# A change to a kernel

A Trainium2 kernel in raw Bass. Each change is traced through the code before it is run; then its result is given, and at the end why.

## The inputs

From the reference program:

~~~python
D_MODEL = 1024
BATCH = 1
SEQ = 2048
DEPTH = 2
DEC_BATCH = 1
DEC_SEQ = 32
PAST_LEN = 1024
CHUNK = 64
N_HEADS = 16
HEAD_DIM = 64
N_KV_HEADS = 4
GQA_GROUP = N_HEADS // N_KV_HEADS
ATTN_WIDTH = N_HEADS * HEAD_DIM
KV_WIDTH = N_KV_HEADS * HEAD_DIM
WINDOW = 128
WINDOW_CHUNKS = WINDOW // CHUNK
POOL_WIDTH = D_MODEL
POOL_WINDOWS = (2, 4, 8, 16)
N_POOL_GROUPS = len(POOL_WINDOWS)
POOL_GROUP_WIDTH = POOL_WIDTH // N_POOL_GROUPS
POOL_HIST = max(POOL_WINDOWS) - 1
N_POOL_LAYERS = (DEPTH + 1) // 2
N_ATTN_LAYERS = DEPTH // 2
NORM_EPS = 1e-6
MASK_VALUE = -1e30
kernel_name = "chunk_streaming_pool_swa_hybrid_step"
_drawn_inputs = setup_inputs
def setup_inputs(seed: int = 0) -> dict:
    key = jax.random.key(seed)
    ks = jax.random.split(key, 18)
    nrm = jax.random.normal
    f32 = jnp.float32
    return {
        "x_prompt": nrm(ks[0], (BATCH, SEQ, D_MODEL), f32),
        "x_sample": nrm(ks[1], (DEC_BATCH, DEC_SEQ, D_MODEL), f32),
        "c_prompt": nrm(ks[2], (BATCH, D_MODEL), f32),
        "c_sample": nrm(ks[3], (DEC_BATCH, D_MODEL), f32),
        "cache_pool": nrm(ks[4], (N_POOL_LAYERS, DEC_BATCH, POOL_HIST, POOL_WIDTH), f32),
        "cache_k": nrm(ks[5], (N_ATTN_LAYERS, DEC_BATCH, min(WINDOW, PAST_LEN), N_KV_HEADS, HEAD_DIM), f32),
        "cache_v": nrm(ks[6], (N_ATTN_LAYERS, DEC_BATCH, min(WINDOW, PAST_LEN), N_KV_HEADS, HEAD_DIM), f32),
        "norm_g": 1.0 + 0.1 * nrm(ks[7], (DEPTH, D_MODEL), f32),
        "ada_w": 0.5 * D_MODEL ** -0.5 * nrm(ks[8], (DEPTH, D_MODEL, 3 * D_MODEL), f32),
        "ada_b": 0.02 * nrm(ks[9], (DEPTH, 3 * D_MODEL), f32),
        "pool_w_in": D_MODEL ** -0.5 * nrm(ks[10], (N_POOL_LAYERS, D_MODEL, 2 * POOL_WIDTH), f32),
        "pool_w_grp": POOL_GROUP_WIDTH ** -0.5 * nrm(ks[11], (N_POOL_LAYERS, N_POOL_GROUPS, POOL_GROUP_WIDTH, POOL_GROUP_WIDTH), f32),
        "pool_scale": 1.0 + 0.1 * nrm(ks[12], (N_POOL_LAYERS, POOL_WIDTH), f32),
        "pool_w_out": POOL_WIDTH ** -0.5 * nrm(ks[13], (N_POOL_LAYERS, POOL_WIDTH, D_MODEL), f32),
        "attn_w_in": D_MODEL ** -0.5 * nrm(ks[14], (N_ATTN_LAYERS, D_MODEL, 2 * ATTN_WIDTH + 2 * KV_WIDTH), f32),
        "attn_sinks": nrm(ks[15], (N_ATTN_LAYERS, N_HEADS), f32),
        "attn_w_out": ATTN_WIDTH ** -0.5 * nrm(ks[16], (N_ATTN_LAYERS, ATTN_WIDTH, D_MODEL), f32),
        "final_g": 1.0 + 0.1 * nrm(ks[17], (D_MODEL,), f32),
    }
def setup_inputs(seed=0):
    import zlib
    import numpy as np
    out = dict(_drawn_inputs(seed))
    spreads = {}
    factors = {'cache_pool': 2.731, 'pool_scale': 3.215, 'attn_sinks': 8.0}
    for name, (base, spread) in spreads.items():
        noise = np.random.default_rng([zlib.crc32(name.encode()), seed]).standard_normal(out[name].shape)
        drawn = base * np.exp(spread * noise) if base else spread * noise
        out[name] = __import__('jax').numpy.asarray(drawn.astype(out[name].dtype))
    for name, factor in factors.items():
        out[name] = (out[name] * factor).astype(out[name].dtype)
    return out
~~~

## The kernel

This version passes the check below. Parts that the changes do not touch are left out, as marked.

~~~python
from contextlib import ExitStack
import concourse.bass as bass
from concourse import mybir
F32 = mybir.dt.float32
F32R = mybir.dt.float32r
I32 = mybir.dt.int32
ALU = mybir.AluOpType
ACT = mybir.ActivationFunctionType
AX_X = mybir.AxisListType.X
P = 128
D_MODEL = 1024
KT = D_MODEL // P
SEQ = 2048
PART = 512
PARTS = SEQ // PART
SAMPLE = 32
COLS = PART + SAMPLE
TILES = PART // P
GROUPS = 4
WINDOWS = (2, 4, 8, 16)
HIST = 16
HEADS = 16
HEAD_DIM = 64
WINDOW = 128
EPS = 1e-6
BIG = 1e33
RING = 4
AHEAD = 2
LOWEST = -3e38
U_PROMPT = 2 * HIST
U_SAMPLE = U_PROMPT + PART + 2 * HIST
U_COLS = U_SAMPLE + SAMPLE
S_COLS = HIST + PART + HIST + SAMPLE
K_CACHE = WINDOW + PART
K_NEW = K_CACHE + WINDOW
K_COLS = K_NEW + SAMPLE
R_ADA_B, R_NORM, R_FINAL, R_POOL, R_C, R_ALL = 0, 48, 64, 72, 80, 96
def slope(h):
    return 2.0 ** (-8.0 * (h + 1) / HEADS)
def spans(c0, w):
    out = []
    if c0 < PART:
        out.append((c0, min(w, PART - c0), 0))
    if c0 + w > PART:
        s = max(c0, PART)
        out.append((s, c0 + w - s, 1))
    return out
class Schedule:
    def __init__(self):
        self.tiles, self.units, self.items, self.steps = [], [], [], []
        self.last_unit = {}
        for l in range(2):
            for n in range(3 * KT):
                self.tiles.append(("ada", l, n))
        for j in range(AHEAD):
            self.steps.append(("W", j))
        for l in range(2):
            for n in range(3 * KT):
                j = 3 * KT * l + n
                self.steps.append(("W", j + AHEAD))
                self.steps.append(("ADA", j))
            self.steps.append(("MOD", l))
        for p in range(PARTS):
            self.part(p)
        self.steps = [s for s in self.steps if s[0] != "W" or s[1] < len(self.tiles)]
        seen = {}
        for u in self.units:
            for kind in (u["kind"], "proj" if u["kind"] in ("u", "gate", "kv", "q", "agate") else None,
                         "anygate" if u["kind"] in ("gate", "agate") else None):
                if kind:
                    u["nth_" + kind] = seen.get(kind, 0) + 1
                    seen[kind] = seen.get(kind, 0) + 1
    def unit_group(self, p, tile, kind, **more):
        s = self.steps
        j = len(self.tiles)
        self.tiles.append(tile)
        s.append(("W", j + AHEAD))
        made = []
        for b, (c0, w) in enumerate(self.blocks(p)):
            made.append(self.unit(p, j, kind, b, c0, w, **more))
        self.last_unit[j] = made[-1]
        return made
    def unit(self, p, j, kind, b, c0, w, **more):
        self.units.append(dict(u=len(self.units), p=p, j=j, kind=kind, b=b, c0=c0, w=w, **more))
        return len(self.units) - 1
    def blocks(self, p):
        return [(0, COLS // 2), (COLS // 2, COLS // 2)] if p == 0 else [(0, PART)]
    def part(self, p):
        s = self.steps
        n_tok = TILES + (p == 0)
        if p == 0:
            for t in range(2):
                s.append(("XL", p, t))
        for t in range(n_tok):
            s.append(("XT", p, t))
            if t + 2 < n_tok:
                s.append(("XL", p, t + 2))
        for k in range(KT):
            s.append(("HS", p, k))
        if p + 1 < PARTS:
# ... lines 101 to 120 left out
        for g in range(GROUPS):
# ... lines 122 to 136 left out
            j = len(self.tiles)
            self.tiles.append(("grp", g))
            s.append(("W", j + AHEAD))
            for m in range(2):
                for b, (c0, w) in enumerate(self.blocks(p)):
                    u = self.unit(p, j, "z", b, c0, w, n=2 * g + m, g=g, m=m)
                    s.append(("U", u))
                    s.extend(late)
                    late = [("E1", u)]
                    self.last_unit[j] = u
            s.extend(late)
        if p in (0, PARTS - 1):
            s.append(("PS", p))
        late = []
        for n in range(KT):
            for u in self.unit_group(p, ("pout", n), "out", n=n, layer=0):
                s.append(("U", u))
                s.append(("E1", u))
                s.extend(late)
                late = [("E2", u)]
        s.extend(late)
        norm[0], layer = 0, 1
        kinds = [(0, 1), (2, 3)] + ([(4,)] if p == 0 else [])
        queue = []
        def item(g, hp, tiles):
            a = len(self.items)
            self.items.append(dict(a=a, p=p, g=g, hp=hp, tiles=tiles, sample=tiles == (4,)))
            return a
        def tick(a):
            if a is not None:
                if self.items[a]["tiles"][0] in (0,):
# ... lines 168 to 216 left out
def trunk_kernel(nc, I, O):
    sched = Schedule()
    tiles, units, items, steps = sched.tiles, sched.units, sched.items, sched.steps
    with ExitStack() as ctx:
        def sb(name, shape, dt=F32):
            return ctx.enter_context(nc.sbuf_tensor(name, shape, dt))
        def ps(name, shape):
            return ctx.enter_context(nc.psum_tensor(name, shape, F32))
        def sem(name):
            return ctx.enter_context(nc.semaphore(name))
# ... lines 227 to 229 left out
        w_hi, w_lo = sb("w_hi", [P, RING, KT * P], F32R), sb("w_lo", [P, RING, KT * P], F32R)
        w_raw = sb("w_raw", [P, 2, KT * P])
        x_in = sb("x_in", [P, 2, D_MODEL])
        work = sb("work", [P, 2, 4 * 256])
        pt_hi, pt_lo = sb("pt_hi", [P, 1024], F32R), sb("pt_lo", [P, 1024], F32R)
        q_st = sb("q_st", [P, 4, COLS], F32R)
        kv_t = sb("kv_t", [P, WINDOW + COLS])
# ... lines 237 to 242 left out
        bias = sb("bias", [P, 4, 2 * WINDOW])
        dist = sb("dist", [P, 2 * WINDOW])
# ... lines 245 to 248 left out
        nat = sb("nat", [P, P])
        ident, ones = sb("ident", [P, P]), sb("ones", [P, P])
        prm_rows, prm = sb("prm_rows", [P, P]), sb("prm", [P, R_ALL])
        hist_rows = x_in[0:HIST - 1, 0, :]
        c_t, c_s = sb("c_t", [P, 16]), sb("c_s", [P, 16])
        c_st = sb("c_st", [P, KT, 4], F32R)
        mod = sb("mod", [P, 2, 3 * KT, 2])
        gain = sb("gain", [P, 2, KT, 2])
        shift_st = sb("shift_st", [P, 2, KT, 4], F32R)
# ... lines 258 to 267 left out
        flat = work[:, :, :].rearrange("p a b -> p (a b)")
        u_rows = [flat[:, i * U_COLS:(i + 1) * U_COLS] for i in range(2)]
        win = flat[:, 2 * U_COLS:2 * U_COLS + S_COLS]
        diag = flat[:, 0:5 * P].rearrange("p (t c) -> p t c", t=5)
        og = acc[:, 0:256]
        h_half = sq[0:HEAD_DIM, 0:PART]
        ps_u = [ps(f"ps_u{i}", [P, 512]) for i in range(3)]
        ps_s, ps_t, ps_o = ps("ps_s", [P, 2, 512]), ps("ps_t", [P, 2, 512]), ps("ps_o", [P, 512])
        s_flat = ps_s[:, :, :].rearrange("p a b -> p (a b)")
        t_flat = ps_t[:, :, :].rearrange("p a b -> p (a b)")
        const_loaded = sem("const_loaded")
        pool_const, dve_const = sem("pool_const"), sem("dve_const")
        raw_loaded = [sem("raw_loaded0"), sem("raw_loaded1")]
        w_hi_ready, w_lo_ready, ada_done = sem("w_hi_ready"), sem("w_lo_ready"), sem("ada_done")
        prm_turned, prm_ready, c_tanh, c_ready, mod_ready = (
            sem("prm_turned"), sem("prm_ready"), sem("c_tanh"), sem("c_ready"), sem("mod_ready"))
        x_loaded = [sem("x_loaded0"), sem("x_loaded1")]
# ... lines 285 to 307 left out
        y_stored = [sem("y_stored0"), sem("y_stored1")]
        dve_chain, act_chain = sem("dve_chain"), sem("act_chain")
        def tile_used(eng, j):
            if j < 6 * KT:
                eng.wait_ge(ada_done, j + 1)
            else:
                eng.wait_ge(unit_done, sched.last_unit[j] + 1)
        loads, per_slot = [], [0, 0]
        for j, t in enumerate(tiles):
            per_slot[j % 2] += 32 if t[0] == "kv" else 16
            loads.append(per_slot[j % 2])
        width = [2 * 2 * P if t[0] == "grp" else KT * P for t in tiles]
        xt = [s for s in steps if s[0] == "XT"]
        xt_at = {s[1:]: n for n, s in enumerate(xt)}
# ... lines 322 to 331 left out
        def nat_free(eng, key):
            before = sum(nat_size[k] for k in nat_order[:nat_order.index(key)])
            if before:
                eng.wait_ge(nat_stored, before)
        def norms(p, r):
            return 3 * p + r + 1
        def cols(p):
            return COLS if p == 0 else PART
        def tok_span(t):
            return (COLS - P, P - SAMPLE) if t == TILES else (t * P, 0)
        def item_blocks(it):
            out = []
            for n, t in enumerate(it["tiles"]):
                for e in range(2):
                    out.append((2 * n + e, t, e, WINDOW if (it["p"] == 0 and t == 0) else 0))
            return out
        def span_of(it):
            if it["sample"]:
                return 0, 4 * SAMPLE
            return (256 if (it["p"] == 0 and it["tiles"][0] == 0) else 0), 1024
        block = ctx.enter_context(nc.Block())
        @block.sync
        def _(sp):
            def load_tile(j):
                t = tiles[j]
                dst = w_raw[:, j % 2, :].rearrange("p (k n) -> p k n", k=KT)
                if j >= 2:
                    sp.wait_ge(w_hi_ready, j - 1)
                    sp.wait_ge(w_lo_ready, j - 1)
                s = raw_loaded[j % 2]
                if t[0] == "ada":
                    sp.dma_start(dst, I["ada_w"][t[1]].rearrange("(k p) n -> p k n", p=P)[:, :, t[2] * P:(t[2] + 1) * P]).then_inc(s, 16)
                elif t[0] == "pin":
                    sp.dma_start(dst, I["pool_w_in"][0].rearrange("(k p) n -> p k n", p=P)[:, :, t[1] * P:(t[1] + 1) * P]).then_inc(s, 16)
                elif t[0] == "grp":
                    sp.dma_start(w_raw[:, j % 2, 0:4 * P].rearrange("p (k n) -> p k n", k=2),
                                 I["pool_w_grp"][0, t[1]].rearrange("(k p) n -> p k n", p=P)).then_inc(s, 16)
                elif t[0] == "pout":
                    sp.dma_start(dst, I["pool_w_out"][0].rearrange("(k p) n -> p k n", p=P)[:, :, t[1] * P:(t[1] + 1) * P]).then_inc(s, 16)
                elif t[0] == "aout":
                    sp.dma_start(dst, I["attn_w_out"][0].rearrange("(k p) n -> p k n", p=P)[:, :, t[1] * P:(t[1] + 1) * P]).then_inc(s, 16)
                elif t[0] == "ain":
                    sp.dma_start(dst, I["attn_w_in"][0].rearrange("(k p) n -> p k n", p=P)[:, :, t[1]:t[1] + P]).then_inc(s, 16)
                else:
                    src = I["attn_w_in"][0].rearrange("(k p) n -> p k n", p=P)
                    for half, at in enumerate((1024, 1280)):
                        sp.dma_start(dst[:, :, half * 64:half * 64 + 64],
                                     src[:, :, at + 64 * t[1]:at + 64 * t[1] + 64]).then_inc(s, 16)
            for name, at in (("ada_b", R_ADA_B), ("norm_g", R_NORM), ("final_g", R_FINAL), ("pool_scale", R_POOL),
                             ("c_prompt", R_C), ("c_sample", R_C + KT)):
                a = I[name] if name != "final_g" else I[name].rearrange("(o n) -> o n", o=1)
                rows = a.rearrange("l (k p) -> (l k) p", p=P)
                sp.dma_start(prm_rows[at:at + rows.shape[0], :], rows).then_inc(const_loaded, 16)
            load_tile(0)
            load_tile(1)
            sp.dma_start(hist_rows, I["cache_pool"][0, 0]).then_inc(const_loaded, 16)
            sp.dma_start(sinks[:, :], I["attn_sinks"].to_broadcast([P, HEADS])).then_inc(const_loaded, 16)
            sp.dma_start(kv_cache[:, :, 0:64], I["cache_k"][0, 0]).then_inc(const_loaded, 16)
            sp.dma_start(kv_cache[:, :, 64:128], I["cache_v"][0, 0]).then_inc(const_loaded, 16)
            sp.dma_start(O[6][0, 0, 0:WINDOW - SAMPLE], I["cache_k"][0, 0, SAMPLE:WINDOW]).then_inc(cache_copied, 16)
            sp.dma_start(O[7][0, 0, 0:WINDOW - SAMPLE], I["cache_v"][0, 0, SAMPLE:WINDOW]).then_inc(cache_copied, 16)
            for st in steps:
                if st[0] == "W" and st[1] + 2 < len(tiles):
                    load_tile(st[1] + 2)
                elif st[0] == "XL":
                    _, p, t = st
                    n = xt_at[(p, t)]
                    if n == 0:
                        sp.wait_ge(prm_ready, 2)
                    if n >= 2:
                        sp.wait_ge(x_squared, n - 1)
                    if t == TILES:
                        sp.dma_start(x_in[P - SAMPLE:P, n % 2, :], I["x_sample"][0]).then_inc(x_loaded[n % 2], 16)
                    else:
                        r0 = p * PART + t * P
                        sp.dma_start(x_in[:, n % 2, :], I["x_prompt"][0, r0:r0 + P, :]).then_inc(x_loaded[n % 2], 16)
            sp.wait_ge(cache_copied, 32)
        @block.tensor
        def _(pe):
            free = {"s": [], "t": [], "o": []}
            def claim(bank, *readers):
                for s, v in free[bank]:
                    pe.wait_ge(s, v)
                free[bank] = list(readers)
            def split_product(out, pairs):
                n = 3 * len(pairs)
                i = 0
                for whi, wlo, xhi, xlo in pairs:
                    for w, x in ((whi, xhi), (whi, xlo), (wlo, xhi)):
                        last = nc.tensor.matmul(out, w, x, start=(i == 0), stop=(i == n - 1))
                        i += 1
                return last
# ... lines 424 to 432 left out
            pe.wait_ge(dve_const, 1)
            pe.wait_ge(c_ready, 1)
            for st in steps:
                kind = st[0]
                if kind == "ADA":
                    j = st[1]
                    l, n = tiles[j][1:]
                    if n == 0:
                        claim("os"[l], (mod_ready, l + 1))
                    out = (ps_o[:, 4 * n:4 * n + 4], s_flat[:, 4 * n:4 * n + 4])[l]
                    pe.wait_ge(w_hi_ready, j + 1)
                    pe.wait_ge(w_lo_ready, j + 1)
                    for k in range(KT):
                        for h, w in enumerate((w_hi, w_lo)):
                            last = nc.tensor.matmul(out, w[:, j % RING, k * P:(k + 1) * P], c_st[:, k, :],
                                                    start=(k == 0 and h == 0), stop=(k == KT - 1 and h == 1))
                    last.then_inc(ada_done, 1)
                elif kind == "XT":
                    _, p, t = st
# ... lines 452 to 480 left out
                elif kind == "U":
                    u = units[st[1]]
                    p, j, c0, w = u["p"], u["j"], u["c0"], u["w"]
                    if u["u"] >= 3:
                        v = units[u["u"] - 3]
                        if v["kind"] in ("u", "kv"):
                            pe.wait_ge(biased, v["nth_proj"])
# ... lines 488 to 492 left out
                            pe.wait_ge(y_ready, v["nth_z"])
                        else:
                            pe.wait_ge(x_new, v["nth_out"])
                    pe.wait_ge(w_hi_ready, j + 1)
                    pe.wait_ge(w_lo_ready, j + 1)
                    bank = ps_u[u["u"] % 3]
                    slot = j % RING
                    if u["kind"] == "z":
# ... lines 501 to 506 left out
                    else:
# ... lines 508 to 524 left out
                             xh[:, k, c0:c0 + w], xl[:, k, c0:c0 + w]) for k in range(KT)])
                        if p == 0 and u["b"] == 0 and u["kind"] != "out":
                            l = 0 if u["kind"] in ("u", "gate") else 1
                            pe.wait_ge(mod_ready, l + 1)
                            for k in range(KT):
                                for h, ww in enumerate((w_hi, w_lo)):
                                    last = nc.tensor.matmul(bank[:, 504:508], ww[:, slot, k * P:(k + 1) * P],
                                                            shift_st[:, l, k, :], start=(k == 0 and h == 0),
                                                            stop=(k == KT - 1 and h == 1))
                    last.then_inc(unit_done, 1)
                elif kind == "PS":
                    p = st[1]
                    claim("o", (state_nat, 1 if p == 0 else 2))
# ... lines 538 to 609 left out
                        for n, t in enumerate(it["tiles"]):
# ... lines 611 to 633 left out
        def _(dve):
            n_chain = [0]
            def link(ins):
                n_chain[0] += 1
                ins.then_inc(dve_chain, 1)
                dve.wait_ge(dve_chain, n_chain[0])
            V = nc.vector
# ... lines 641 to 650 left out
            link(last)
            link(V.reciprocal(inv_n[:, :, :], inv_n[:, :, :]))
            dve.wait_ge(pool_const, 3)
            link(V.tensor_copy(dist[:, :], flat[:, 0:2 * WINDOW].bitcast(I32)))
            link(V.scalar_tensor_tensor(out=dist[:, :], in0=dist[:, :], scalar=-1.0, in1=dist[:, :], op0=ALU.mult, op1=ALU.max))
            V.memset(dist[0:64, 192:256], BIG)
            V.memset(dist[64:128, 0:64], BIG).then_inc(dve_const, 1)
            dve.wait_ge(const_loaded, 10 * 16)
            link(V.tensor_scalar(neg_sink[:, :], sinks[:, :], -1.0, None, ALU.mult))
            dve.wait_ge(c_tanh, 1)
            link(V.scalar_tensor_tensor(out=c_s[:, :], in0=c_t[:, :], scalar=1.0, in1=prm[:, R_C:R_C + 16], op0=ALU.add, op1=ALU.mult))
            link(V.tensor_scalar(c_s[:, :], c_s[:, :], 0.5, None, ALU.mult))
            cs = c_s[:, :].rearrange("p (v k) -> p k v", v=2)
            link(V.tensor_copy(c_st[:, :, 0:2], cs))
            V.tensor_tensor(c_st[:, :, 2:4], cs, c_st[:, :, 0:2].bitcast(F32), ALU.subtract).then_inc(c_ready, 1)
            link(V.tensor_scalar(half_ps[:, :], prm[:, R_POOL:R_POOL + KT], 0.5, None, ALU.mult))
            dve.wait_ge(prm_turned, 2)
            V.tensor_copy(u_cache[:, :, 1:HIST], s_flat[:, 0:KT * HIST].rearrange("p (k c) -> p k c", k=KT)[:, :, 0:HIST - 1]).then_inc(prm_ready, 1)
            for st in steps:
                kind = st[0]
                if kind == "MOD":
                    l = st[1]
                    dve.wait_ge(ada_done, 24 * (l + 1))
                    src = (ps_o[:, 0:96], s_flat[:, 0:96])[l].rearrange("p (n h v) -> p n v h", h=2, v=2)
                    link(V.tensor_reduce(mod[:, l], src, AX_X, ALU.add))
                    link(V.tensor_tensor(mod[:, l], mod[:, l],
                                         prm[:, R_ADA_B + 24 * l:R_ADA_B + 24 * (l + 1)].unsqueeze(2).to_broadcast([P, 24, 2]), ALU.add))
                    V.scalar_tensor_tensor(out=gain[:, l], in0=mod[:, l, KT:2 * KT, :], scalar=1.0,
                                           in1=prm[:, R_NORM + KT * l:R_NORM + KT * (l + 1)].unsqueeze(2).to_broadcast([P, KT, 2]),
                                           op0=ALU.add, op1=ALU.mult)
                    link(V.tensor_copy(shift_st[:, l, :, 0:2], mod[:, l, 0:KT, :]))
                    V.tensor_tensor(shift_st[:, l, :, 2:4], mod[:, l, 0:KT, :], shift_st[:, l, :, 0:2].bitcast(F32),
                                    ALU.subtract).then_inc(mod_ready, 1)
                    dve.wait_ge(mod_ready, l + 1)
                elif kind == "XT":
                    _, p, t = st
                    if t % 2 == 1:
# ... lines 688 to 724 left out
                elif kind == "E1":
                    u = units[st[1]]
                    p, c0, w, k = u["p"], u["c0"], u["w"], u["kind"]
                    bank = ps_u[u["u"] % 3]
                    dve.wait_ge(unit_done, u["u"] + 1)
                    if k in ("u", "gate", "kv", "q", "agate"):
                        if p == 0 and u["b"] == 0:
                            V.tensor_reduce(wb[:, u["n"], :], bank[:, 504:508].rearrange("p (h v) -> p v h", h=2), AX_X, ALU.add)
                        dve.wait_ge(rb_ready, 2 * p + (1 if k in ("u", "gate") else 2))
                        V.tensor_tensor(bank[:, 0:w], bank[:, 0:w], rstd_b[:, c0:c0 + w], ALU.mult).then_inc(scaled, 1)
                    elif k == "z":
                        i = u["m"]
# ... lines 737 to 868 left out
                    nb = 2 * len(it["tiles"])
# ... lines 870 to 912 left out
                    nt = len(it["tiles"])
# ... lines 914 to 935 left out
        def _(act):
            A = nc.scalar.activation
# ... lines 938 to 941 left out
            for st in steps:
                kind = st[0]
                if kind == "W":
                    j = st[1]
                    act.wait_ge(raw_loaded[j % 2], loads[j])
                    if j >= RING:
                        tile_used(act, j - RING)
                    A(w_hi[:, j % RING, 0:width[j]], w_raw[:, j % 2, 0:width[j]], ACT.Copy).then_inc(w_hi_ready, 1)
                elif kind == "XT":
                    _, p, t = st
# ... lines 952 to 964 left out
                elif kind == "HS":
                    _, p, k = st
                    if k == 0:
                        act.wait_ge(x_put_dve, xt_dve[(p, TILES - 1)])
                        act.wait_ge(x_put_act, xt_act[(p, TILES if p == 0 else TILES - 2)])
                        act.wait_ge(mod_ready, 1)
                    for c, w, v in spans(0, cols(p)):
                        last = A(h_hi[:, k, c:c + w], x_res[:, k, c:c + w], ACT.Copy, scale=gain[:, 0, k, v:v + 1])
                    last.then_inc(h_hi_ready, 1)
# ... lines 974 to 982 left out
                elif kind == "E1":
# ... lines 984 to 1037 left out
                    else:
                        l, n = u["layer"], u["n"]
                        if u["b"] == len(sched.blocks(p)) - 1:
# ... lines 1041 to 1046 left out
                            else:
                                act.wait_ge(yo_lo, sum(1 for x in items if x["p"] <= p))
                                act.wait_ge(og_ready, sum(1 for x in items if x["p"] <= p))
                            A(sq[:, 0:cols(p)], x_res[:, n, 0:cols(p)], ACT.Square).then_inc(sq_ready, 1)
                            if l == 0:
                                for c, ww, v in spans(0, cols(p)):
                                    last = A(h_hi[:, n, c:c + ww], x_res[:, n, c:c + ww], ACT.Copy, scale=gain[:, 1, n, v:v + 1])
                                last.then_inc(h_hi_ready, 1)
                            else:
# ... lines 1056 to 1105 left out
                    nb = 2 * len(it["tiles"])
# ... lines 1107 to 1132 left out
                    nt = len(it["tiles"])
# ... lines 1134 to 1144 left out
        def _(pool):
            G = nc.gpsimd
            G.memset(ident[:, :], 0.0).then_inc(pool_const, 1)
            pool.wait_ge(pool_const, 1)
            G.affine_select(out=ident[:, :], in_=ident[:, :], compare_op=ALU.not_equal, fill=1.0, base=0,
                            pattern=[[-1, P]], channel_multiplier=1).then_inc(pool_const, 1)
            G.iota(flat[:, 0:2 * WINDOW].bitcast(I32), pattern=[[1, 2 * WINDOW]], base=-WINDOW, channel_multiplier=-1).then_inc(pool_const, 1)
            pool.wait_ge(dve_const, 2)
            split = 0
            for st in steps:
                kind = st[0]
                if kind == "W":
                    j = st[1]
                    split = j + 1
                    pool.wait_ge(w_hi_ready, j + 1)
                    pool.wait_ge(raw_loaded[j % 2], loads[j])
                    G.tensor_tensor(w_lo[:, j % RING, 0:width[j]], w_raw[:, j % 2, 0:width[j]],
                                    w_hi[:, j % RING, 0:width[j]].bitcast(F32), ALU.subtract).then_inc(w_lo_ready, 1)
                elif kind == "NA":
                    _, p, r = st
                    nt = TILES + (p == 0)
# ... lines 1166 to 1196 left out
                elif kind == "SM":
# ... lines 1198 to 1200 left out
                    pool.wait_ge(sink_ready, a + 1)
                    r = slice(P - SAMPLE, P) if it["sample"] else slice(0, P)
                    if it["sample"]:
                        pool.wait_ge(w_lo_ready, split)
                        pool.wait_ge(norm_ready, a)
                        pool.wait_ge(bias_ready, 8 * it["p"] + 2 * it["g"] + it["hp"] + 1)
                    for n, t in enumerate(it["tiles"]):
# ... lines 1208 to 1245 left out
_INS = ['x_prompt', 'x_sample', 'c_prompt', 'c_sample', 'cache_pool', 'cache_k', 'cache_v', 'norm_g', 'ada_w', 'ada_b',
        'pool_w_in', 'pool_w_grp', 'pool_scale', 'pool_w_out', 'attn_w_in', 'attn_sinks', 'attn_w_out', 'final_g']
_KV = (1, 1, WINDOW, 4, HEAD_DIM)
_OUTS = [(1, SEQ, D_MODEL), (1, SAMPLE, D_MODEL), (1, 1, HIST - 1, D_MODEL), _KV, _KV, (1, 1, HIST - 1, D_MODEL), _KV, _KV]
def kernel(**inputs):
# ... lines 1251 to 1255 left out
    for name in _INS:
        a = _np.ascontiguousarray(inputs[name])
        arrays[f"in_{name}_dram"] = a
        ins[name] = nc.dram_tensor(f"in_{name}_dram", a.shape, mybir.dt.from_np(a.dtype), kind="ExternalInput").ap()
    outs = [nc.dram_tensor(f"out_{i}_dram", shape, F32, kind="ExternalOutput").ap() for i, shape in enumerate(_OUTS)]
# ... lines 1261 to 1264 left out
~~~

## The check

Each version is built for the chip and then run in the instruction-level simulator with its race detector on. The run must end, and the outputs must be finite and agree with the reference within bounds. A version can fail by a data race, a semaphore race, a deadlock, NaN or inf, wrong values, a read of memory that it has not written, or a refusal by the build. The simulator fills memory that was never written with NaN and refuses most reads of bytes that still belong to an earlier tile. The race detector takes semaphore waits and drains, with what follows from them, as order. Queue order serves between TensorE's matmuls and transposes, except in the row-tile case below; on another engine it does not order a compute instruction's write after an earlier compute instruction's read, whatever the distance. It also counts as data races, when nothing orders them, two engines on one PSUM bank and 32-partition quadrant, reads included; two matmuls from different row tiles of one tiling mode into one bank and quadrant; and two Pool instructions in which different Q7 cores both read or both write the same 16 partitions, the cores being counted from each operand's start partition. A wait on an engine's compute instruction covers its earlier compute instructions. Most reads of SBUF or PSUM bytes last written under another tensor's name are refused, padding included.

## Change 1, to the kernel above

~~~diff
--- before.py
+++ after.py
@@ -26,6 +26,8 @@
 BIG = 1e33
 RING = 4
 AHEAD = 2
+LANDING = 4
+RIDE = 508
 LOWEST = -3e38
 U_PROMPT = 2 * HIST
 U_SAMPLE = U_PROMPT + PART + 2 * HIST
@@ -49,17 +51,14 @@
     def __init__(self):
         self.tiles, self.units, self.items, self.steps = [], [], [], []
         self.last_unit = {}
-        for l in range(2):
-            for n in range(3 * KT):
-                self.tiles.append(("ada", l, n))
-        for j in range(AHEAD):
-            self.steps.append(("W", j))
-        for l in range(2):
-            for n in range(3 * KT):
-                j = 3 * KT * l + n
-                self.steps.append(("W", j + AHEAD))
-                self.steps.append(("ADA", j))
-            self.steps.append(("MOD", l))
+        self.riders = []
+        for l, what in ((0, 2), (1, 1), (1, 0), (1, 2)):
+            self.riders += [("ada", l, KT * what + n) for n in range(KT)]
+        self.mods = [(0, 1), (0, 0), (0, 2), (1, 1), (1, 0), (1, 2)]
+        self.direct = 2 * KT
+        for what in (1, 0):
+            for n in range(KT):
+                self.tiles.append(("ada", 0, KT * what + n))
         for p in range(PARTS):
             self.part(p)
         self.steps = [s for s in self.steps if s[0] != "W" or s[1] < len(self.tiles)]
@@ -76,10 +75,23 @@
         self.tiles.append(tile)
         s.append(("W", j + AHEAD))
         made = []
+        ride = self.ride(p, kind)
         for b, (c0, w) in enumerate(self.blocks(p)):
             made.append(self.unit(p, j, kind, b, c0, w, **more))
         self.last_unit[j] = made[-1]
+        self.carry(made[-1], ride)
         return made
+    def ride(self, p, kind):
+        if p or not self.riders or kind not in ("u", "gate", "z", "out"):
+            return None
+        r = len(self.tiles)
+        self.tiles.append(self.riders.pop(0))
+        self.steps.append(("W", r + AHEAD))
+        return r
+    def carry(self, u, ride):
+        if ride is not None:
+            self.units[u]["ride"] = ride
+            self.last_unit[ride] = u
     def unit(self, p, j, kind, b, c0, w, **more):
         self.units.append(dict(u=len(self.units), p=p, j=j, kind=kind, b=b, c0=c0, w=w, **more))
         return len(self.units) - 1
@@ -91,10 +103,23 @@
         if p == 0:
             for t in range(2):
                 s.append(("XL", p, t))
-        for t in range(n_tok):
-            s.append(("XT", p, t))
-            if t + 2 < n_tok:
-                s.append(("XL", p, t + 2))
+            for j in range(self.direct):
+                s.append(("ADA", j))
+                if j % 2 == 0 and j // 2 - 1 in range(n_tok):
+                    t = j // 2 - 1
+                    s.append(("XT", p, t))
+                    if t + 2 < n_tok:
+                        s.append(("XL", p, t + 2))
+                if j == KT - 1:
+                    s.append(("MOD", 0, 1))
+            for j in range(AHEAD):
+                s.append(("W", self.direct + j))
+            s.append(("MOD", 0, 0))
+        else:
+            for t in range(n_tok):
+                s.append(("XT", p, t))
+                if t + 2 < n_tok:
+                    s.append(("XL", p, t + 2))
         for k in range(KT):
             s.append(("HS", p, k))
         if p + 1 < PARTS:
@@ -137,9 +162,12 @@
             j = len(self.tiles)
             self.tiles.append(("grp", g))
             s.append(("W", j + AHEAD))
+            rides = [self.ride(p, "z") for m in range(2)]
             for m in range(2):
                 for b, (c0, w) in enumerate(self.blocks(p)):
                     u = self.unit(p, j, "z", b, c0, w, n=2 * g + m, g=g, m=m)
+                    if b:
+                        self.carry(u, rides[m])
                     s.append(("U", u))
                     s.extend(late)
                     late = [("E1", u)]
@@ -147,6 +175,9 @@
             s.extend(late)
         if p in (0, PARTS - 1):
             s.append(("PS", p))
+        if p == 0:
+            for m in self.mods[2:5]:
+                s.append(("MOD",) + m)
         late = []
         for n in range(KT):
             for u in self.unit_group(p, ("pout", n), "out", n=n, layer=0):
@@ -155,6 +186,8 @@
                 s.extend(late)
                 late = [("E2", u)]
         s.extend(late)
+        if p == 0:
+            s.append(("MOD", 1, 2))
         norm[0], layer = 0, 1
         kinds = [(0, 1), (2, 3)] + ([(4,)] if p == 0 else [])
         queue = []
@@ -249,7 +282,6 @@
         nat = sb("nat", [P, P])
         ident, ones = sb("ident", [P, P]), sb("ones", [P, P])
         prm_rows, prm = sb("prm_rows", [P, P]), sb("prm", [P, R_ALL])
-        hist_rows = x_in[0:HIST - 1, 0, :]
         c_t, c_s = sb("c_t", [P, 16]), sb("c_s", [P, 16])
         c_st = sb("c_st", [P, KT, 4], F32R)
         mod = sb("mod", [P, 2, 3 * KT, 2])
@@ -270,6 +302,10 @@
         win = flat[:, 2 * U_COLS:2 * U_COLS + S_COLS]
         diag = flat[:, 0:5 * P].rearrange("p (t c) -> p t c", t=5)
         og = acc[:, 0:256]
+        c_pairs = c_s[:, :].rearrange("p (v k) -> p k v", v=2)
+        hist_rows = bias[0:HIST - 1, :, :].rearrange("p a b -> p (a b)")
+        offsets = kv_t[:, 0:2 * WINDOW]
+        landing = [w_raw[:, 0, :], w_raw[:, 1, :], work[:, 0, :], work[:, 1, :]]
         h_half = sq[0:HEAD_DIM, 0:PART]
         ps_u = [ps(f"ps_u{i}", [P, 512]) for i in range(3)]
         ps_s, ps_t, ps_o = ps("ps_s", [P, 2, 512]), ps("ps_t", [P, 2, 512]), ps("ps_o", [P, 512])
@@ -278,7 +314,8 @@
         const_loaded = sem("const_loaded")
         pool_const, dve_const = sem("pool_const"), sem("dve_const")
         raw_loaded = [sem("raw_loaded0"), sem("raw_loaded1")]
-        w_hi_ready, w_lo_ready, ada_done = sem("w_hi_ready"), sem("w_lo_ready"), sem("ada_done")
+        work_loaded = [sem("work_loaded0"), sem("work_loaded1")]
+        w_hi_ready, w_lo_pool, w_lo_dve, ada_done = sem("w_hi_ready"), sem("w_lo_pool"), sem("w_lo_dve"), sem("ada_done")
         prm_turned, prm_ready, c_tanh, c_ready, mod_ready = (
             sem("prm_turned"), sem("prm_ready"), sem("c_tanh"), sem("c_ready"), sem("mod_ready"))
         x_loaded = [sem("x_loaded0"), sem("x_loaded1")]
@@ -308,14 +345,21 @@
         y_stored = [sem("y_stored0"), sem("y_stored1")]
         dve_chain, act_chain = sem("dve_chain"), sem("act_chain")
         def tile_used(eng, j):
-            if j < 6 * KT:
-                eng.wait_ge(ada_done, j + 1)
-            else:
+            if j >= direct:
                 eng.wait_ge(unit_done, sched.last_unit[j] + 1)
-        loads, per_slot = [], [0, 0]
+        direct = sched.direct
+        mod_at = {m: i + 1 for i, m in enumerate(sched.mods)}
+        lo_on_dve = [t[0] == "ada" for t in tiles]
+        def hi_split(eng, j):
+            eng.wait_ge(w_hi_ready, j + 1 - direct)
+        def lo_split(eng, j):
+            n = sum(1 for i in range(direct, j + 1) if lo_on_dve[i] == lo_on_dve[j])
+            eng.wait_ge(w_lo_dve if lo_on_dve[j] else w_lo_pool, n)
+        loads, per_slot = [], {}
         for j, t in enumerate(tiles):
-            per_slot[j % 2] += 32 if t[0] == "kv" else 16
-            loads.append(per_slot[j % 2])
+            slot = j % LANDING if j < direct else j % 2
+            per_slot[slot] = per_slot.get(slot, 0) + (32 if t[0] == "kv" else 16)
+            loads.append(per_slot[slot])
         width = [2 * 2 * P if t[0] == "grp" else KT * P for t in tiles]
         xt = [s for s in steps if s[0] == "XT"]
         xt_at = {s[1:]: n for n, s in enumerate(xt)}
@@ -354,11 +398,14 @@
         def _(sp):
             def load_tile(j):
                 t = tiles[j]
-                dst = w_raw[:, j % 2, :].rearrange("p (k n) -> p k n", k=KT)
-                if j >= 2:
-                    sp.wait_ge(w_hi_ready, j - 1)
-                    sp.wait_ge(w_lo_ready, j - 1)
-                s = raw_loaded[j % 2]
+                slot = j % LANDING if j < direct else j % 2
+                dst = landing[slot].rearrange("p (k n) -> p k n", k=KT)
+                if j >= direct + 2:
+                    hi_split(sp, j - 2)
+                    lo_split(sp, j - 2)
+                elif j >= LANDING:
+                    sp.wait_ge(ada_done, j - LANDING + 1)
+                s = (raw_loaded + work_loaded)[slot]
                 if t[0] == "ada":
                     sp.dma_start(dst, I["ada_w"][t[1]].rearrange("(k p) n -> p k n", p=P)[:, :, t[2] * P:(t[2] + 1) * P]).then_inc(s, 16)
                 elif t[0] == "pin":
@@ -382,8 +429,8 @@
                 a = I[name] if name != "final_g" else I[name].rearrange("(o n) -> o n", o=1)
                 rows = a.rearrange("l (k p) -> (l k) p", p=P)
                 sp.dma_start(prm_rows[at:at + rows.shape[0], :], rows).then_inc(const_loaded, 16)
-            load_tile(0)
-            load_tile(1)
+            for j in range(LANDING):
+                load_tile(j)
             sp.dma_start(hist_rows, I["cache_pool"][0, 0]).then_inc(const_loaded, 16)
             sp.dma_start(sinks[:, :], I["attn_sinks"].to_broadcast([P, HEADS])).then_inc(const_loaded, 16)
             sp.dma_start(kv_cache[:, :, 0:64], I["cache_k"][0, 0]).then_inc(const_loaded, 16)
@@ -391,13 +438,13 @@
             sp.dma_start(O[6][0, 0, 0:WINDOW - SAMPLE], I["cache_k"][0, 0, SAMPLE:WINDOW]).then_inc(cache_copied, 16)
             sp.dma_start(O[7][0, 0, 0:WINDOW - SAMPLE], I["cache_v"][0, 0, SAMPLE:WINDOW]).then_inc(cache_copied, 16)
             for st in steps:
-                if st[0] == "W" and st[1] + 2 < len(tiles):
+                if st[0] == "ADA" and st[1] + LANDING < direct + 2:
+                    load_tile(st[1] + LANDING)
+                elif st[0] == "W" and st[1] + 2 < len(tiles):
                     load_tile(st[1] + 2)
                 elif st[0] == "XL":
                     _, p, t = st
                     n = xt_at[(p, t)]
-                    if n == 0:
-                        sp.wait_ge(prm_ready, 2)
                     if n >= 2:
                         sp.wait_ge(x_squared, n - 1)
                     if t == TILES:
@@ -436,16 +483,14 @@
                 kind = st[0]
                 if kind == "ADA":
                     j = st[1]
-                    l, n = tiles[j][1:]
-                    if n == 0:
-                        claim("os"[l], (mod_ready, l + 1))
-                    out = (ps_o[:, 4 * n:4 * n + 4], s_flat[:, 4 * n:4 * n + 4])[l]
-                    pe.wait_ge(w_hi_ready, j + 1)
-                    pe.wait_ge(w_lo_ready, j + 1)
+                    n = tiles[j][2]
+                    if j == 0:
+                        claim("o", (mod_ready, 2))
+                    slot = j % LANDING
+                    pe.wait_ge((raw_loaded + work_loaded)[slot], loads[j])
                     for k in range(KT):
-                        for h, w in enumerate((w_hi, w_lo)):
-                            last = nc.tensor.matmul(out, w[:, j % RING, k * P:(k + 1) * P], c_st[:, k, :],
-                                                    start=(k == 0 and h == 0), stop=(k == KT - 1 and h == 1))
+                        last = nc.tensor.matmul(ps_o[:, 2 * n:2 * n + 2], landing[slot][:, k * P:(k + 1) * P], c_pairs[:, k, :],
+                                                start=(k == 0), stop=(k == KT - 1))
                     last.then_inc(ada_done, 1)
                 elif kind == "XT":
                     _, p, t = st
@@ -493,8 +538,8 @@
                             pe.wait_ge(y_ready, v["nth_z"])
                         else:
                             pe.wait_ge(x_new, v["nth_out"])
-                    pe.wait_ge(w_hi_ready, j + 1)
-                    pe.wait_ge(w_lo_ready, j + 1)
+                    hi_split(pe, j)
+                    lo_split(pe, j)
                     bank = ps_u[u["u"] % 3]
                     slot = j % RING
                     if u["kind"] == "z":
@@ -525,12 +570,20 @@
                              xh[:, k, c0:c0 + w], xl[:, k, c0:c0 + w]) for k in range(KT)])
                         if p == 0 and u["b"] == 0 and u["kind"] != "out":
                             l = 0 if u["kind"] in ("u", "gate") else 1
-                            pe.wait_ge(mod_ready, l + 1)
+                            pe.wait_ge(mod_ready, mod_at[(l, 0)])
                             for k in range(KT):
                                 for h, ww in enumerate((w_hi, w_lo)):
                                     last = nc.tensor.matmul(bank[:, 504:508], ww[:, slot, k * P:(k + 1) * P],
                                                             shift_st[:, l, k, :], start=(k == 0 and h == 0),
                                                             stop=(k == KT - 1 and h == 1))
+                    if "ride" in u:
+                        r = u["ride"]
+                        hi_split(pe, r)
+                        lo_split(pe, r)
+                        for k in range(KT):
+                            for h, ww in enumerate((w_hi, w_lo)):
+                                last = nc.tensor.matmul(bank[:, RIDE:RIDE + 4], ww[:, r % RING, k * P:(k + 1) * P],
+                                                        c_st[:, k, :], start=(k == 0 and h == 0), stop=(k == KT - 1 and h == 1))
                     last.then_inc(unit_done, 1)
                 elif kind == "PS":
                     p = st[1]
@@ -651,7 +704,7 @@
             link(last)
             link(V.reciprocal(inv_n[:, :, :], inv_n[:, :, :]))
             dve.wait_ge(pool_const, 3)
-            link(V.tensor_copy(dist[:, :], flat[:, 0:2 * WINDOW].bitcast(I32)))
+            link(V.tensor_copy(dist[:, :], offsets.bitcast(I32)))
             link(V.scalar_tensor_tensor(out=dist[:, :], in0=dist[:, :], scalar=-1.0, in1=dist[:, :], op0=ALU.mult, op1=ALU.max))
             V.memset(dist[0:64, 192:256], BIG)
             V.memset(dist[64:128, 0:64], BIG).then_inc(dve_const, 1)
@@ -660,28 +713,44 @@
             dve.wait_ge(c_tanh, 1)
             link(V.scalar_tensor_tensor(out=c_s[:, :], in0=c_t[:, :], scalar=1.0, in1=prm[:, R_C:R_C + 16], op0=ALU.add, op1=ALU.mult))
             link(V.tensor_scalar(c_s[:, :], c_s[:, :], 0.5, None, ALU.mult))
-            cs = c_s[:, :].rearrange("p (v k) -> p k v", v=2)
-            link(V.tensor_copy(c_st[:, :, 0:2], cs))
-            V.tensor_tensor(c_st[:, :, 2:4], cs, c_st[:, :, 0:2].bitcast(F32), ALU.subtract).then_inc(c_ready, 1)
+            link(V.tensor_copy(c_st[:, :, 0:2], c_pairs))
+            V.tensor_tensor(c_st[:, :, 2:4], c_pairs, c_st[:, :, 0:2].bitcast(F32), ALU.subtract).then_inc(c_ready, 1)
             link(V.tensor_scalar(half_ps[:, :], prm[:, R_POOL:R_POOL + KT], 0.5, None, ALU.mult))
             dve.wait_ge(prm_turned, 2)
             V.tensor_copy(u_cache[:, :, 1:HIST], s_flat[:, 0:KT * HIST].rearrange("p (k c) -> p k c", k=KT)[:, :, 0:HIST - 1]).then_inc(prm_ready, 1)
             for st in steps:
                 kind = st[0]
                 if kind == "MOD":
-                    l = st[1]
-                    dve.wait_ge(ada_done, 24 * (l + 1))
-                    src = (ps_o[:, 0:96], s_flat[:, 0:96])[l].rearrange("p (n h v) -> p n v h", h=2, v=2)
-                    link(V.tensor_reduce(mod[:, l], src, AX_X, ALU.add))
-                    link(V.tensor_tensor(mod[:, l], mod[:, l],
-                                         prm[:, R_ADA_B + 24 * l:R_ADA_B + 24 * (l + 1)].unsqueeze(2).to_broadcast([P, 24, 2]), ALU.add))
-                    V.scalar_tensor_tensor(out=gain[:, l], in0=mod[:, l, KT:2 * KT, :], scalar=1.0,
-                                           in1=prm[:, R_NORM + KT * l:R_NORM + KT * (l + 1)].unsqueeze(2).to_broadcast([P, KT, 2]),
-                                           op0=ALU.add, op1=ALU.mult)
-                    link(V.tensor_copy(shift_st[:, l, :, 0:2], mod[:, l, 0:KT, :]))
-                    V.tensor_tensor(shift_st[:, l, :, 2:4], mod[:, l, 0:KT, :], shift_st[:, l, :, 0:2].bitcast(F32),
-                                    ALU.subtract).then_inc(mod_ready, 1)
-                    dve.wait_ge(mod_ready, l + 1)
+                    _, l, what = st
+                    ns = slice(KT * what, KT * (what + 1))
+                    if (l, what) in sched.mods[:2]:
+                        dve.wait_ge(ada_done, KT * mod_at[(l, what)])
+                        src = ps_o[:, 2 * KT * what:2 * KT * (what + 1)].rearrange("p (n v) -> p n v", v=2)
+                    else:
+                        src = mod[:, l, ns, :]
+                    add = V.tensor_tensor(mod[:, l, ns, :], src,
+                                          prm[:, R_ADA_B + 24 * l + KT * what:R_ADA_B + 24 * l + KT * (what + 1)]
+                                          .unsqueeze(2).to_broadcast([P, KT, 2]), ALU.add)
+                    if what == 0:
+                        link(add)
+                        link(V.tensor_copy(shift_st[:, l, :, 0:2], mod[:, l, ns, :]))
+                        V.tensor_tensor(shift_st[:, l, :, 2:4], mod[:, l, ns, :], shift_st[:, l, :, 0:2].bitcast(F32),
+                                        ALU.subtract).then_inc(mod_ready, 1)
+                    elif what == 1:
+                        link(add)
+                        V.scalar_tensor_tensor(out=gain[:, l], in0=mod[:, l, ns, :], scalar=1.0,
+                                               in1=prm[:, R_NORM + KT * l:R_NORM + KT * (l + 1)].unsqueeze(2).to_broadcast([P, KT, 2]),
+                                               op0=ALU.add, op1=ALU.mult).then_inc(mod_ready, 1)
+                    else:
+                        add.then_inc(mod_ready, 1)
+                    dve.wait_ge(mod_ready, mod_at[(l, what)])
+                elif kind == "W":
+                    j = st[1]
+                    if lo_on_dve[j]:
+                        hi_split(dve, j)
+                        dve.wait_ge(raw_loaded[j % 2], loads[j])
+                        V.tensor_tensor(w_lo[:, j % RING, 0:width[j]], w_raw[:, j % 2, 0:width[j]],
+                                        w_hi[:, j % RING, 0:width[j]].bitcast(F32), ALU.subtract).then_inc(w_lo_dve, 1)
                 elif kind == "XT":
                     _, p, t = st
                     if t % 2 == 1:
@@ -727,6 +796,9 @@
                     p, c0, w, k = u["p"], u["c0"], u["w"], u["kind"]
                     bank = ps_u[u["u"] % 3]
                     dve.wait_ge(unit_done, u["u"] + 1)
+                    if "ride" in u:
+                        l, n = tiles[u["ride"]][1:]
+                        link(V.tensor_reduce(mod[:, l, n, :], bank[:, RIDE:RIDE + 4].rearrange("p (h v) -> p v h", h=2), AX_X, ALU.add))
                     if k in ("u", "gate", "kv", "q", "agate"):
                         if p == 0 and u["b"] == 0:
                             V.tensor_reduce(wb[:, u["n"], :], bank[:, 504:508].rearrange("p (h v) -> p v h", h=2), AX_X, ALU.add)
@@ -944,8 +1016,7 @@
                 if kind == "W":
                     j = st[1]
                     act.wait_ge(raw_loaded[j % 2], loads[j])
-                    if j >= RING:
-                        tile_used(act, j - RING)
+                    tile_used(act, j - RING)
                     A(w_hi[:, j % RING, 0:width[j]], w_raw[:, j % 2, 0:width[j]], ACT.Copy).then_inc(w_hi_ready, 1)
                 elif kind == "XT":
                     _, p, t = st
@@ -967,7 +1038,7 @@
                     if k == 0:
                         act.wait_ge(x_put_dve, xt_dve[(p, TILES - 1)])
                         act.wait_ge(x_put_act, xt_act[(p, TILES if p == 0 else TILES - 2)])
-                        act.wait_ge(mod_ready, 1)
+                        act.wait_ge(mod_ready, mod_at[(0, 1)])
                     for c, w, v in spans(0, cols(p)):
                         last = A(h_hi[:, k, c:c + w], x_res[:, k, c:c + w], ACT.Copy, scale=gain[:, 0, k, v:v + 1])
                     last.then_inc(h_hi_ready, 1)
@@ -1049,6 +1120,7 @@
                                 act.wait_ge(og_ready, sum(1 for x in items if x["p"] <= p))
                             A(sq[:, 0:cols(p)], x_res[:, n, 0:cols(p)], ACT.Square).then_inc(sq_ready, 1)
                             if l == 0:
+                                act.wait_ge(mod_ready, mod_at[(1, 1)])
                                 for c, ww, v in spans(0, cols(p)):
                                     last = A(h_hi[:, n, c:c + ww], x_res[:, n, c:c + ww], ACT.Copy, scale=gain[:, 1, n, v:v + 1])
                                 last.then_inc(h_hi_ready, 1)
@@ -1148,18 +1220,20 @@
             pool.wait_ge(pool_const, 1)
             G.affine_select(out=ident[:, :], in_=ident[:, :], compare_op=ALU.not_equal, fill=1.0, base=0,
                             pattern=[[-1, P]], channel_multiplier=1).then_inc(pool_const, 1)
-            G.iota(flat[:, 0:2 * WINDOW].bitcast(I32), pattern=[[1, 2 * WINDOW]], base=-WINDOW, channel_multiplier=-1).then_inc(pool_const, 1)
+            G.iota(offsets.bitcast(I32), pattern=[[1, 2 * WINDOW]], base=-WINDOW, channel_multiplier=-1).then_inc(pool_const, 1)
             pool.wait_ge(dve_const, 2)
             split = 0
             for st in steps:
                 kind = st[0]
                 if kind == "W":
                     j = st[1]
-                    split = j + 1
-                    pool.wait_ge(w_hi_ready, j + 1)
+                    if lo_on_dve[j]:
+                        continue
+                    split = j
+                    hi_split(pool, j)
                     pool.wait_ge(raw_loaded[j % 2], loads[j])
                     G.tensor_tensor(w_lo[:, j % RING, 0:width[j]], w_raw[:, j % 2, 0:width[j]],
-                                    w_hi[:, j % RING, 0:width[j]].bitcast(F32), ALU.subtract).then_inc(w_lo_ready, 1)
+                                    w_hi[:, j % RING, 0:width[j]].bitcast(F32), ALU.subtract).then_inc(w_lo_pool, 1)
                 elif kind == "NA":
                     _, p, r = st
                     nt = TILES + (p == 0)
@@ -1201,7 +1275,7 @@
                     pool.wait_ge(sink_ready, a + 1)
                     r = slice(P - SAMPLE, P) if it["sample"] else slice(0, P)
                     if it["sample"]:
-                        pool.wait_ge(w_lo_ready, split)
+                        lo_split(pool, split)
                         pool.wait_ge(norm_ready, a)
                         pool.wait_ge(bias_ready, 8 * it["p"] + 2 * it["g"] + it["hp"] + 1)
                     for n, t in enumerate(it["tiles"]):
~~~

### Trace

1. The diff in order.
   - Constants `LANDING` and `RIDE`. `Schedule` makes 16 direct ada tiles (`what` 1, then 0) and 32 riders. `ride` adds a tile and a W step, and `carry` sets `last_unit`.
   - `part(0)` interleaves ADA, XT, XL and MOD. The grp loop adds two riders ahead of its units. MOD steps move to after PS and after the pout group.
   - `hist_rows` moves to `bias`, the iota to `kv_t`, and `landing` uses `w_raw` and `work`.
   - New semaphores are `work_loaded`, `w_lo_pool` and `w_lo_dve`. `hi_split`, `lo_split`, `loads` and `tile_used` are renumbered.
   - SP's `load_tile` has new gates, and XL drops its `prm_ready` wait.
   - PE's ADA is plain F32 into `ps_o`. Riders write columns 508:512 of a `ps_u` bank.
   - DVE has a MOD per third, a rider split and a rider reduce. ACT has new `mod_ready` values. Pool skips rider tiles.

2. Do landing slots and counts agree? Tiles 0 to 3 fill slots 0 to 3. Tile 8 enters slot 0 after `ada_done` >= 5, when tile 4 is done. Tile 14 uses slot 2 after >= 11. Tiles 16 and 17 enter slots 0 and 1 after >= 13 and >= 14. ADA loads stop at 17 through `st[1] + LANDING < direct + 2`. W16 then loads 18 after the splits of 16. In slot 0, direct tiles 0, 4, 8 and 12 give 64, so `loads[16]` is 80. Each next load follows the previous consumer, so the waits cannot be met by another load's increments.

3. Are the direct operands legal and written? `landing` and `c_pairs` are both F32. The last write of `c_s` is linked before the instruction that raises `c_ready`, and PE waits on `c_ready` 1. The output is two fp32 columns, at `2 * n`, with n from 8 to 15 first and then 0 to 7. That is columns 16:32, then 0:16, all within one bank. Each group starts and finishes before the next, so cleared written-bits do no harm. This closes.

4. Who touches `ps_o` during the direct phase? PE claims it once: `if j == 0: claim("o", (mod_ready, 2))`. That call waits on earlier readers and records the new reader for the next claim only. The step list near the middle is ADA 6, XT(0,2), XL(0,4), ADA 7, MOD(0,1), ADA 8, XT(0,3), and so on.
   - DVE at MOD(0,1): `dve.wait_ge(ada_done, KT * mod_at[(l, what)])` is a wait for 8. It then reads `ps_o[:, 16:32]` in the add on all 128 partitions.
   - PE at ADA 8: its only wait is on `(raw_loaded + work_loaded)[0]` for `loads[8]` = 48. SP issued that load after `ada_done` >= 5. It then writes `ps_o[:, 0:2]` on all 128 partitions.

5. Can something else order that read before ADA 8? The load of tile 8 needs only `ada_done` 5, which comes before MOD's condition of 8. XT(0,2) precedes MOD on every queue, and XT(0,3) follows ADA 8 in PE order. Hidden XT lines can therefore give PE no news of DVE's later MOD read before ADA 8. The `mod_ready` increment of this third reaches PE only through a later claim of "o" or a unit's wait. Different columns do not help: the Trainium skill's PSUM page says collisions go by bank and 32-partition quadrant, and that a read during matmuls needs another bank or quadrant. The old order waited for all 24 tiles of a layer before reading, and layer 1 used `ps_s`. Here PE writes and the DVE read share one bank with no order. This is a data race on every schedule, since nothing orders either after the other.

6. MOD(0,0) waits for `ada_done` 16, after the last direct matmul. Its read is before `mod_ready` 2, which the next claim of "o" awaits. That read closes.

7. Do the moved buffers close? The iota writes `kv_t` and DVE's copy into `dist` waits on `pool_const` 3. `kv_t` is real storage under the same name at write and read. `hist_rows` is 4 * 256 = 1024 columns, matching the cache row. The readers that turn it are in left-out lines, and so are the first writers of `bias`; nothing is charged there. Whether hidden XT or NA lines touch `work` before ADA ends is also unprinted.

8. Rider columns: w is 272 at most in part 0, and shift products use 504:508, so 508:512 is disjoint. The z units have w = 272 too. The rider group is the last of its bank, so its start flag harms no open group. The reduce waits on `unit_done` and reads after the whole unit. `mod` entries are linked before MOD reads them. This closes.

9. Can the grp riders block? Let grp be tile j, riders j+1 and j+2. W(j+2), W(j+3) and W(j+4) all precede the four z units u0 to u3 of part 0. ACT at W(j+4) calls `tile_used(act, j)`, which waits for `unit_done` of u3. PE at u3 looks at v = u0, kind z, and waits `y_ready` for it. That needs u0 to be evacuated in E1, which comes after W(j+4) on ACT.

10. Could DVE evacuate u0 alone? The next tiles are j+3 (a u or pout tile) and j+4, its rider, as 32 riders match 8 u, 8 gate and 8 out tiles and, two each, 4 grp tiles. Hence `lo_on_dve[j+4]` is true, and DVE at W(j+4) waits `w_hi_ready` for j+4, which ACT has not made. Its E1 of u0 is later too. Pool cannot read PSUM by the Trainium skill's PSUM page. ACT, DVE and PE wait in a circle: a hang at the first grp of part 0, assuming the left-out lines 122 to 136 put the u and gate groups of g around grp as the tile counts suggest.

11. Ordering of the findings. The unordered PE write and DVE read of `ps_o` come at ADA 8, in the opening phase. The circle of step 9 is reached only after norms and the first u and gate units. The race needs no hidden line and stands on every schedule, while a raw build has no printed step that would refuse the circle beforehand. The forecast is that the race detector reports the shared `ps_o` bank first, with the hang behind it.

Verdict before the run: it fails with a data race (chance of passing: 3 in 100).

### Result

The version failed with a data race.

~~~text
PsumBankConflict: PSUM bank conflict (core 0): DVE READ(ps_o) and the earlier PE WRITE(ps_o) both use PSUM bank 7, partitions 0-31, and nothing orders them: the earlier instruction is PE instruction #105 and engine DVE is only synchronized with PE instructions through #97.
Prior Instruction I-1032 :  PE Matmult out=[dt.float32@ps_o_set:[[512, 128], [1, 2]]] in=[dt.float32@c_s_set+7:[[16, 128], [8, 2]], dt.float32@w_raw_set+896:[[2048, 128], [1, 128]]] start_tensor_calc=False stop_tensor_calc=True tile_size=(128, 128) tile_position=(0, 0)  update:S[ada_done]++1
Current Instruction I-13305 : DVE TensorTensor wait:S[ada_done]>=8 out=[dt.float32@mod_set+16:[[96, 128], [1, 16]]] in=[dt.float32@ps_o_set+16:[[512, 128], [1, 16]], dt.float32@prm_set+8:[[96, 128], [1, 8], [0, 2]]] op=AluOpType.add  update:S[dve_chain]++1
~~~

## Trying a fix

Steps 4 and 5 found it: the DVE read of `ps_o` from column 16 is `MOD(0,1)`, and PE #105 is the last matmul of ADA 8, while DVE knows PE only through #97. PE needs `mod_ready` 1 before ADA 8. Step 9's circle needs the second grp rider's W after the z units.

~~~diff
--- before.py
+++ after.py
@@ -164,4 +164,5 @@
             s.append(("W", j + AHEAD))
             rides = [self.ride(p, "z") for m in range(2)]
+            held = [s.pop()] if rides[1] is not None else []
             for m in range(2):
                 for b, (c0, w) in enumerate(self.blocks(p)):
@@ -174,4 +175,5 @@
                     self.last_unit[j] = u
             s.extend(late)
+            s.extend(held)
         if p in (0, PARTS - 1):
             s.append(("PS", p))
@@ -487,4 +489,6 @@
                     if j == 0:
                         claim("o", (mod_ready, 2))
+                    elif j == KT:
+                        pe.wait_ge(mod_ready, mod_at[(0, 1)])
                     slot = j % LANDING
                     pe.wait_ge((raw_loaded + work_loaded)[slot], loads[j])
~~~

`mod_ready` 1 follows the linked `ps_o` read and needs only ADA 0 to 7, so no circle arises. The held W(j+4) now follows u3; riders j+1 and j+2 are still split before the z units, and W order stays rising. Left to fear are left-out lines: ACT reading a unit's bank beside the rider reduce, early writers of `work` or `bias`, and bank claims in XT. These keep the odds moderate. Chance of passing: 68 in 100.

The patched version passed the check.

The run confirms that the version with both edits passes; it was not run on a chip. The wait cures the race and gives up the overlap of ADA 8 with the first `MOD`. No run tested the held W alone, so it does not prove the circle. The forecast's "needs only ADA 0 to 7" is false: DVE raises `mod_ready` 1 after its earlier queue too, `dve.wait_ge(prm_turned, 2)` included. That this earlier queue closes no circle with PE rests partly on left-out lines; the passing run bears it out.

## Why change 1 failed

The deciding rule, from the check and the Trainium skill's PSUM page, is that two engines on one bank and quadrant need an order even at different columns. The old kernel read layer 0 in `ps_o` once, after all 24 of its tiles, while layer 1 went to `ps_s`.

A chip would be harmed where the accesses overlap: the PSUM page gives `PSUM_COLLISION`, status 1004 and wrong read data.

The trace in hindsight. The forecast was right. Steps 4 and 5 decided it, and the failing run bears out that no left-out XT line orders the pair.

Steps 9 and 10 named a second fault, a circle at W(j+4). No run shows it, and step 10 leaned on left-out lines 122 to 136. The patched version does not have it: `s.pop()` takes that W step out, and `s.extend(held)` returns it after the four z units and their last E1. Step 7 left the hidden readers of `hist_rows` and users of `work` open; the patched version keeps both placements and passes.

To carry over. When a result that was read once after all its matmuls is now read in parts, check whether TensorE's next part goes to the same PSUM bank and quadrant, and whether it is ordered after that read; disjoint columns give no protection.
